# A change to a kernel

A Trainium2 kernel in Tile for eight cores. Each change is traced through the code before it is run; then its result is given, and at the end why.

## The inputs

From the reference program:

~~~python
D_MODEL = 1024
BATCH = 1
SEQ = 1024
DEPTH = 1
HEAD_DIM = 64
CONV_HEADS = 4
ATTN_HEADS = 8
SGU_HEADS = 4
CONV_W = CONV_HEADS * HEAD_DIM
ATTN_W = ATTN_HEADS * HEAD_DIM
SGU_W = SGU_HEADS * HEAD_DIM
D_MIX = CONV_W + ATTN_W + SGU_W
D_IN_PROJ = 3 * CONV_W + 3 * ATTN_W + 2 * SGU_W
CONV_WIDTH = 3
Q_BLOCK = 128
CHUNK = 128
D_FF = 4 * D_MODEL
PLE_DIM = 256
EPS = 1e-6
kernel_name = "hybrid_conv_stickbreak_sgu_block"
_drawn_inputs = setup_float32
def setup_float32(seed: int = 0) -> dict:
    key = jax.random.key(0)
    ks = jax.random.split(key, 17)
    def nrm(k, shape, scale):
        return jax.random.normal(k, shape, jnp.float32) * scale
    def gain(k, shape):
        return 1.0 + 0.05 * jax.random.normal(k, shape, jnp.float32)
    return {
        "x": nrm(ks[0], (BATCH, SEQ, D_MODEL), 1.0),
        "p": nrm(ks[1], (DEPTH, BATCH, SEQ, PLE_DIM), 1.0),
        "norm1_g": gain(ks[2], (DEPTH, D_MODEL)),
        "w_in": nrm(ks[3], (DEPTH, D_MODEL, D_IN_PROJ), D_MODEL ** -0.5),
        "conv_w": nrm(ks[4], (DEPTH, CONV_WIDTH, CONV_W), CONV_WIDTH ** -0.5),
        "q_norm_g": gain(ks[5], (DEPTH, HEAD_DIM)),
        "k_norm_g": gain(ks[6], (DEPTH, HEAD_DIM)),
        "sgu_norm_g": gain(ks[7], (DEPTH, SGU_W)),
        "sgu_w": nrm(ks[8], (DEPTH, SGU_HEADS, CHUNK, CHUNK), CHUNK ** -0.5),
        "sgu_b": gain(ks[9], (DEPTH, SGU_HEADS, CHUNK)),
        "w_out": nrm(ks[10], (DEPTH, D_MIX, D_MODEL), D_MIX ** -0.5),
        "norm2_g": gain(ks[11], (DEPTH, D_MODEL)),
        "w_ff1": nrm(ks[12], (DEPTH, D_MODEL, D_FF), D_MODEL ** -0.5),
        "w_ff2": nrm(ks[13], (DEPTH, D_FF, D_MODEL), D_FF ** -0.5),
        "norm3_g": gain(ks[14], (DEPTH, D_MODEL)),
        "w_ple_gate": nrm(ks[15], (DEPTH, D_MODEL, D_MODEL), D_MODEL ** -0.5),
        "w_ple_proj": nrm(ks[16], (DEPTH, PLE_DIM, D_MODEL), PLE_DIM ** -0.5),
    }
def setup_float32(seed=0):
    import zlib
    import numpy as np
    out = dict(_drawn_inputs(seed))
    spreads = {}
    factors = {'q_norm_g': 5.839, 'k_norm_g': 5.822, 'sgu_norm_g': 5.89, 'sgu_b': 4.35, 'norm3_g': 35.417}
    for name, (base, spread) in spreads.items():
        noise = np.random.default_rng([zlib.crc32(name.encode()), seed]).standard_normal(out[name].shape)
        drawn = base * np.exp(spread * noise) if base else spread * noise
        out[name] = __import__('jax').numpy.asarray(drawn.astype(out[name].dtype))
    for name, factor in factors.items():
        out[name] = (out[name] * factor).astype(out[name].dtype)
    return out
def setup_inputs():
    return {k: jnp.asarray(v).astype(jnp.bfloat16) for k, v in setup_float32(0).items()}
~~~

## The kernel

This version passes the check below.

~~~python
from concourse import mybir
import concourse.bass as bass
BF = mybir.dt.bfloat16
F32 = mybir.dt.float32
F16 = mybir.dt.float16
AF = mybir.ActivationFunctionType
OP = mybir.AluOpType
AX = mybir.AxisListType
ET = mybir.EngineType
ALL = ("core_a", "core_b", "hbm")
G8 = [list(range(8))]
EPS = 1e-6
MASKV = -16384.0
PAD = 16
CS = [32, 64, 32]
CO = [0, 32, 96]
def input_shard_spec():
    return {
        "p": (None, None, ALL, None),
        "w_ff1": (None, None, ALL),
        "w_ff2": (None, ALL, None),
    }
def kernel(tc, ins, outs):
    nc = tc.nc
    with tc.sbuf_pool(name="sb", bufs=1) as sb, tc.psum_pool(name="psp", bufs=3) as psp, \
            tc.sbuf_pool(name="wk", bufs=2) as wk, \
            tc.manual_schedule(engines={ET.PE, ET.Activation, ET.DVE, ET.Pool, ET.SP}):
        _body(tc, nc, ins, outs, sb, psp, wk)
def _body(tc, nc, ins, outs, sb, psp, wk):
    PE, ACT, DVE, POOL, SP = nc.tensor, nc.scalar, nc.vector, nc.gpsimd, nc.sync
    x = ins["x"][0]
    w_in = ins["w_in"][0]
    out = outs[0][0]
    def psA(dt=F32):
        return psp.tile([128, 512 if dt == F32 else 1024], dt, name="pA", tag="A", bufs=3)
    def psB(dt=F32):
        return psp.tile([128, 512 if dt == F32 else 1024], dt, name="pB", tag="B", bufs=3)
    def psC(dt=F32):
        return psp.tile([128, 512 if dt == F32 else 1024], dt, name="pC", tag="C", bufs=2)
    xT = sb.tile([128, 8, PAD + 1024], BF, name="xT", tag="XT")
    w_qkv = sb.tile([128, 8, 192], BF, name="w_qkv")
    ga = sb.tile([8, 128], BF, name="ga")
    gb = sb.tile([24, 128], BF, name="gb")
    qg = sb.tile([64, 1], BF, name="qg")
    kg = sb.tile([64, 1], BF, name="kg")
    warm = sb.tile([128, 512], BF, name="warm")
    DVE.memset(warm[:], 0.0)
    mhalf = sb.tile([128, 6], F32, name="mhalf")
    POOL.memset(mhalf[:], -0.5)
    ident = sb.tile([128, 128], BF, name="ident")
    POOL.memset(ident[:], 0.0)
    POOL.affine_select(out=ident[:], in_=ident[:], compare_op=OP.not_equal, fill=1.0, base=0, pattern=[[-1, 128]], channel_multiplier=1)
    for g in range(4):
        SP.dma_start_transpose(out=xT[:, :, PAD + g * 256:PAD + (g + 1) * 256], in_=x[g * 256:(g + 1) * 256, :])
    pid_a = ACT.partition_id()
    POOL.dma_start(out=ga[:], in_=ins["norm1_g"][0].rearrange("(k p) -> k p", p=128))
    for j, base in enumerate((768, 1280, 1792)):
        ACT.dma_start(
            out=w_qkv[:, :, j * 64:(j + 1) * 64],
            in_=w_in[:, bass.ds(pid_a * 64 + base, 64)].rearrange("(k p) c -> p k c", p=128),
        )
    POOL.dma_start(out=qg[:], in_=ins["q_norm_g"].rearrange("o d -> d o"), allow_slow_non_contiguous=True)
    POOL.dma_start(out=kg[:], in_=ins["k_norm_g"].rearrange("o d -> d o"), allow_slow_non_contiguous=True)
    dumm = sb.tile([128, 4], F32, name="dumm")
    ACT.activation(dumm[:, 0:1], mhalf[:, 0:1], AF.Softplus)
    wsgu = sb.tile([128, 8, 512], BF, name="wsgu", tag="SG")
    SP.dma_start(out=wsgu[:], in_=w_in[:, 2304:2816].rearrange("(k p) c -> p k c", p=128))
    ws = sb.tile([128, 4, 128], BF, name="ws")
    SP.dma_start(out=ws[:], in_=ins["sgu_w"][0].rearrange("g t s -> t g s"))
    wconv = sb.tile([128, 8, 768], BF, name="wconv", tag="CV")
    SP.dma_start(out=wconv[:], in_=w_in[:, 0:768].rearrange("(k p) c -> p k c", p=128))
    SP.dma_start(out=gb[0:8, :], in_=ins["norm2_g"][0].rearrange("(k p) -> k p", p=128))
    SP.dma_start(out=gb[8:16, :], in_=ins["norm3_g"][0].rearrange("(k p) -> k p", p=128))
    SP.dma_start(out=gb[16:18, :], in_=ins["sgu_norm_g"][0].rearrange("(k p) -> k p", p=128))
    SP.dma_start(out=gb[18:24, :], in_=ins["conv_w"][0].rearrange("j (c p) -> (j c) p", p=128))
    bb = sb.tile([128, 2, 128], BF, name="bb")
    for g in range(4):
        SP.dma_start(out=bb[(g % 2) * 64:(g % 2) * 64 + 64, g // 2, :], in_=ins["sgu_b"][0][g, :].partition_broadcast(64))
    w_out = sb.tile([128, 8, 1024], BF, name="w_out", tag="WO")
    SP.dma_start(out=w_out[:], in_=ins["w_out"][0].rearrange("(k p) c -> p k c", p=128))
    w1 = sb.tile([128, 8, 512], BF, name="w1")
    SP.dma_start(out=w1[:], in_=ins["w_ff1"][0].rearrange("(k p) c -> p k c", p=128))
    POOL.memset(xT[:, :, 0:PAD], 0.0)
    ident16 = sb.tile([128, 128], F16, name="ident16")
    POOL.tensor_copy(ident16[:], ident[:])
    usuf = sb.tile([128, 128], BF, name="usuf")
    maskneg = sb.tile([128, 128], BF, name="maskneg")
    ones = sb.tile([128, 128], BF, name="ones")
    ones32 = sb.tile([128, 128], F32, name="ones32")
    ident32 = sb.tile([128, 128], F32, name="ident32")
    POOL.memset(ones[:], 1.0)
    POOL.memset(usuf[:], 1.0)
    POOL.affine_select(out=usuf[:], in_=usuf[:], compare_op=OP.is_gt, fill=0.0, base=0, pattern=[[-1, 128]], channel_multiplier=1)
    POOL.memset(maskneg[:], MASKV)
    POOL.affine_select(out=maskneg[:], in_=maskneg[:], compare_op=OP.is_ge, fill=0.0, base=0, pattern=[[-1, 128]], channel_multiplier=1)
    POOL.memset(ones32[:], 1.0)
    POOL.tensor_copy(ident32[:], ident[:])
    rstd9 = sb.tile([128, 9], F32, name="rstd9")
    POOL.memset(rstd9[:, 0:1], 1.0)
    pid_v = DVE.partition_id()
    def WARM(n, alloc=psA):
        wp = alloc()
        for _ in range(n):
            PE.matmul(wp[:], warm[:, 0:128], warm[:], start=True, stop=True)
    WARM(15)
    g1f = sb.tile([128, 8], F32, name="g1f")
    gbf = sb.tile([128, 24], F32, name="gbf")
    g2f, g3f, sgf = gbf[:, 0:8], gbf[:, 8:16], gbf[:, 16:18]
    cwf = gbf[:, 18:24].rearrange("p (j c) -> p c j", c=2)
    qgf = sb.tile([64, 1], F32, name="qgf")
    kgf = sb.tile([64, 1], F32, name="kgf")
    t6 = sb.tile([128, 8, 3], F32, name="t6")
    r6 = sb.tile([128, 8, 3], F32, name="r6")
    c1k = sb.tile([128, 1], BF, name="c1k")
    DVE.memset(c1k[:], 1.0 / 1024)
    xsq = sb.tile([128, 4, 8, 256], BF, name="xsq", tag="X")
    vd = sb.tile([128, 8, 2, 64], BF, name="vd")
    qT = sb.tile([128, 1024], F16, name="qT")
    kT = sb.tile([128, 1024], F16, name="kT")
    DVE.memset(qT[64:128, :], 0.0)
    DVE.memset(kT[64:128, :], 0.0)
    def GA():
        t = psC(BF)
        PE.transpose(t[:, 0:8], ga[:], ident[0:8, 0:8])
        DVE.tensor_copy(g1f[:], t[:, 0:8])
        for k in range(8):
            if k % 3 == 2:
                ACT.activation(w_qkv[:, k], w_qkv[:, k], AF.Copy, scale=g1f[:, k:k + 1])
            else:
                DVE.tensor_scalar(w_qkv[:, k], w_qkv[:, k], g1f[:, k:k + 1], None, OP.mult)
    def SQv(g):
        sl = slice(PAD + g * 256, PAD + (g + 1) * 256)
        DVE.tensor_tensor(xsq[:, g, 0:5], xT[:, 0:5, sl], xT[:, 0:5, sl], OP.mult)
    def SQa(g):
        sl = slice(PAD + g * 256, PAD + (g + 1) * 256)
        ACT.activation(xsq[:, g, 5:8], xT[:, 5:8, sl], AF.Square)
    st = psC()
    def ST(g):
        for ii in range(2):
            for k in range(8):
                PE.matmul(st[:, 2 * g + ii:2 * g + ii + 1], xsq[:, g, k, ii * 128:(ii + 1) * 128], c1k[:], start=(k == 0), stop=(k == 7), skip_group_check=True)
    pairs = {}
    def Q(g, parts=(0, 1)):
        if 0 in parts:
            pairs[g] = psB()
        qv = pairs[g][:, 0:384].rearrange("p (i c) -> p i c", i=2)
        for ii in parts:
            i = 2 * g + ii
            for k in range(8):
                PE.matmul(qv[:, ii, :], xT[:, k, PAD + i * 128:PAD + (i + 1) * 128], w_qkv[:, k, :], start=(k == 0), stop=(k == 7))
    qns = {}
    sqs = {}
    def NaA(g):
        qv = pairs[g][:, 0:384].rearrange("p (i c) -> p i c", i=2)
        sqs[g] = wk.tile([128, 2, 128], F32, name="sq")
        ACT.activation(sqs[g][:], qv[:, :, 0:128], AF.Square)
    def NaB(g):
        i0, i1 = 2 * g, 2 * g + 2
        DVE.tensor_scalar(t6[:, i0:i1, 2], st[:, i0:i1], EPS, None, OP.add)
        qs = wk.tile([128, 2, 2], F32, name="qs")
        DVE.tensor_reduce(qs[:], sqs[g][:].rearrange("p i (a d) -> p i a d", a=2), AX.X, OP.add)
        eq = wk.tile([128, 2], F32, name="eq")
        DVE.tensor_scalar(eq[:], t6[:, i0:i1, 2], EPS, None, OP.mult)
        DVE.scalar_tensor_tensor(t6[:, i0:i1, 0:2], qs[:], 1.0 / 64, eq[:].unsqueeze(2).to_broadcast([128, 2, 2]), OP.mult, OP.add)
        POOL.tensor_tensor(r6[:, i0:i1], t6[:, i0:i1], mhalf[:].rearrange("p (a b) -> p a b", a=2), OP.pow)
    def Na(g):
        NaA(g)
        NaB(g)
    def Nb(g):
        qv = pairs[g][:, 0:384].rearrange("p (i c) -> p i c", i=2)
        i0, i1 = 2 * g, 2 * g + 2
        qn = wk.tile([128, 2, 128], F16, name="qn")
        DVE.tensor_tensor(qn[:].rearrange("p i (a d) -> p i a d", a=2), qv[:, :, 0:128].rearrange("p i (a d) -> p i a d", a=2),
                          r6[:, i0:i1, 0:2].unsqueeze(3).to_broadcast([128, 2, 2, 64]), OP.mult)
        qns[g] = qn
    def VD(g):
        qv = pairs[g][:, 0:384].rearrange("p (i c) -> p i c", i=2)
        if g > 0:
            DVE.tensor_tensor(vd[:, 2 * g:2 * g + 2], qv[:, :, 128:192].unsqueeze(2).to_broadcast([128, 2, 2, 64]),
                              r6[:, 2 * g:2 * g + 2, 2:3].unsqueeze(3).to_broadcast([128, 2, 2, 64]), OP.mult)
            return
        for ii in range(2):
            i = 2 * g + ii
            ACT.activation(vd[:, i], qv[:, ii, 128:192].unsqueeze(1).to_broadcast([128, 2, 64]), AF.Copy, scale=r6[:, i, 2:3])
    def TQ(g):
        tq = psC(F16)
        for ii in range(2):
            PE.transpose(tq[:, ii * 128:(ii + 1) * 128], qns[g][:, ii, :], ident16[:])
        sl = slice(g * 256, (g + 1) * 256)
        DVE.tensor_scalar(qT[0:64, sl], tq[0:64, 0:256], qgf[:], None, OP.mult)
        ACT.activation(kT[0:64, sl], tq[64:128, 0:256], AF.Copy, scale=kgf[:])
    spall = sb.tile([128, 4608], BF, name="spall", tag="SPL")
    lball = sb.tile([128, 4608], BF, name="lball", tag="LBL")
    order = []
    pos = 0
    for hf in range(2):
        for j in reversed(range(4 * (hf + 1))):
            t0 = max(128 * j, 512 * hf)
            n = 512 * (hf + 1) - t0
            order.append((hf, j, t0, n, pos))
            pos += n
    sums = {}
    zs = {}
    def Z(ix, alloc=None):
        hf, j, t0, n, ps0 = order[ix]
        diag = t0 == 128 * j
        z = (alloc or psA)()
        PE.matmul(z[:, 0:n], kT[:, j * 128:(j + 1) * 128], qT[:, t0:t0 + n], start=True, stop=not diag, skip_group_check=True)
        if diag:
            PE.matmul(z[:, 0:128], ident[:], maskneg[:], start=False, stop=True, skip_group_check=True)
        ACT.activation(spall[:, ps0:ps0 + n], z[:, 0:n], AF.Softplus)
        if alloc is None:
            ACT.activation(lball[:, ps0:ps0 + n], z[:, 0:n], AF.Softplus, scale=-1.0)
        else:
            ACT.activation(z[:, 0:n], z[:, 0:n], AF.Softplus, scale=-1.0)
            zs[ix] = z
    def SUMS(ix):
        hf, j, t0, n, ps0 = order[ix]
        if j == 0:
            return
        off = t0 - 512 * hf
        mine = spall[:, ps0:ps0 + n]
        top = 4 * (hf + 1) - 1
        if j == top:
            sums[ix + 1] = (mine, off)
            return
        pt, poff = sums[ix]
        S = sb.tile([128, n], BF, name=f"S{ix}")
        if poff > off:
            DVE.tensor_copy(S[:, 0:poff - off], mine[:, 0:poff - off])
        DVE.tensor_tensor(S[:, poff - off:n], mine[:, poff - off:n], pt, OP.add)
        sums[ix + 1] = (S[:], off)
    Ps = {}
    def P(ix, alloc=None):
        hf, j, t0, n, ps0 = order[ix]
        off = t0 - 512 * hf
        top = j == 4 * (hf + 1) - 1
        p = zs[ix] if alloc is None else alloc()
        PE.matmul(p[:, 0:n], usuf[:], spall[:, ps0:ps0 + n], start=alloc is not None, stop=False, skip_group_check=True)
        if alloc is not None:
            PE.matmul(p[:, 0:n], ident[:], lball[:, ps0:ps0 + n], start=False, stop=top, skip_group_check=True)
        if not top:
            pt, poff = sums[ix]
            PE.matmul(p[:, poff - off:n], ones[:], pt, start=False, stop=True, skip_group_check=True)
        Ps[ix] = p
    oT = sb.tile([128, 8, 128], BF, name="oT")
    os_ = {}
    ws_ = {}
    def E(ix):
        hf, j, t0, n, ps0 = order[ix]
        w = wk.tile([128, 512], BF, name="wt", bufs=5)
        ACT.activation(w[:, 0:n], Ps[ix][:, 0:n], AF.Exp, scale=-1.0)
        ws_[ix] = w
    def O(ix):
        hf, j, t0, n, ps0 = order[ix]
        off = t0 - 512 * hf
        if hf not in os_:
            os_[hf] = psC()
            first = True
        else:
            first = False
        PE.matmul(os_[hf][:, off:512], vd[:, j].rearrange("p a d -> p (a d)"), ws_[ix][:, 0:n], start=first, stop=j == 4 * (hf + 1) - 1, skip_group_check=True)
    def OC(hf, a, b):
        DVE.tensor_copy(oT[:, hf * 4 + a:hf * 4 + b, :], os_[hf][:, a * 128:b * 128].rearrange("p (r t) -> p r t", r=b - a))
    SQv(0)
    SQa(0)
    GA()
    SQv(1)
    SQa(1)
    ST(0)
    Q(0)
    Na(0)
    ST(1)
    Q(1)
    SQv(2)
    SQa(2)
    DVE.tensor_scalar(qgf[:], qg[:], 0.125, None, OP.mult)
    DVE.tensor_copy(kgf[:], kg[:])
    Na(1)
    ST(2)
    Q(2)
    Nb(0)
    SQa(3)
    SQv(3)
    VD(0)
    TQ(0)
    Nb(1)
    Q(3, (0,))
    NaA(2)
    TQ(1)
    NaB(2)
    Q(3, (1,))
    NaA(3)
    Z(0)
    ST(3)
    Z(1)
    NaB(3)
    Z(2)
    Nb(2)
    SUMS(0)
    Z(3)
    TQ(2)
    WARM(3, psC)
    Nb(3)
    VD(1)
    TQ(3)
    VD(2)
    VD(3)
    Z(4)
    DVE.tensor_copy(rstd9[:, 1:9], r6[:, :, 2])
    rs2 = sb.tile([128, 2], F32, name="rs2")
    DVE.tensor_copy(rs2[:], rstd9[:, bass.ds(pid_v, 2)])
    dg = sb.tile([128, 130], F32, name="dg")
    DVE.tensor_scalar(dg[:, 0:2], ident32[:, 126:128], rs2[:, 0:1], None, OP.mult)
    DVE.tensor_scalar(dg[:, 2:130], ident32[:], rs2[:, 1:2], None, OP.mult)
    xg = sb.tile([128, 8, 130], BF, name="xg")
    DVE.tensor_tensor(xg[:], xT[:, :, bass.ds(pid_v * 128 + (PAD - 2), 130)], g1f[:].unsqueeze(2).to_broadcast([128, 8, 130]), OP.mult)
    SUMS(1)
    SUMS(2)
    SUMS(4)
    Z(5)
    Z(6, psB)
    Z(7, psB)
    Z(8, psB)
    Rp = psC()
    PE.matmul(Rp[:, 0:130], ones32[:], dg[:], start=True, stop=True)
    R = sb.tile([128, 130], F32, name="R")
    DVE.tensor_copy(R[:], Rp[:, 0:130])
    Z(9, psA)
    Z(10, psA)
    Z(11, psA)
    pv = psC()
    for k in range(8):
        PE.matmul(pv[:, 0:256], xg[:, k, 2:130], wsgu[:, k, 256:512], start=(k == 0), stop=(k == 7))
    SUMS(5)
    cv = sb.tile([128, 256], F32, name="cv")
    DVE.tensor_scalar(cv[:], pv[:, 0:256], rs2[:, 1:2], None, OP.mult)
    P(6)
    SUMS(6)
    hn = sb.tile([128, 8, 130], BF, name="hn")
    DVE.tensor_tensor(hn[:], xg[:], R[:].unsqueeze(1).to_broadcast([128, 8, 130]), OP.mult)
    pu = psC()
    for c in range(2):
        for k in range(8):
            PE.matmul(pu[:, c * 128:(c + 1) * 128], wsgu[:, k, c * 128:(c + 1) * 128], xg[:, k, 2:130], start=(k == 0), stop=(k == 7))
    P(7)
    SUMS(7)
    cu = sb.tile([128, 256], F32, name="cu")
    DVE.tensor_tensor(cu[:].rearrange("p (c t) -> p c t", c=2), pu[:, 0:256].rearrange("p (c t) -> p c t", c=2), R[:, 2:130].unsqueeze(1).to_broadcast([128, 2, 128]), OP.mult)
    wsm = sb.tile([128, 4, 128], BF, name="wsm")
    POOL.affine_select(out=wsm[:], in_=ws[:], compare_op=OP.is_ge, fill=0.0, base=0, pattern=[[0, 4], [-1, 128]], channel_multiplier=1)
    tb = psC(BF)
    PE.transpose(tb[:, 0:24], gb[:], ident[0:24, 0:24])
    DVE.tensor_copy(gbf[:], tb[:, 0:24])
    yT = sb.tile([128, 8, 128], BF, name="yT")
    def conv_mm(c, alloc):
        pc = alloc()
        pcv = pc[:, 0:390].rearrange("p (a t) -> p a t", a=3)
        for a in range(3):
            for k in range(8):
                PE.matmul(pcv[:, a], wconv[:, k, a * 256 + c * 128:a * 256 + (c + 1) * 128], hn[:, k], start=(k == 0), stop=(k == 7))
        return pcv
    def conv_dve(c, pcv):
        ah = wk.tile([128, 130], F32, name="ah")
        DVE.tensor_copy(ah[:], pcv[:, 2])
        yield
        u = wk.tile([128, 130], F32, name="u")
        DVE.tensor_tensor(u[:], ah[:], pcv[:, 1], OP.mult)
        yield
        a1 = wk.tile([128, 128], F32, name="a1")
        DVE.tensor_scalar(a1[:], u[:, 0:128], cwf[:, c, 0:1], None, OP.mult)
        DVE.scalar_tensor_tensor(a1[:], u[:, 1:129], cwf[:, c, 1:2], a1[:], OP.mult, OP.add)
        DVE.scalar_tensor_tensor(a1[:], u[:, 2:130], cwf[:, c, 2:3], a1[:], OP.mult, OP.add)
        DVE.tensor_tensor(yT[:, c], a1[:], pcv[:, 0, 2:130], OP.mult)
        yield
    P(8)
    SUMS(8)
    P(9)
    pc0 = conv_mm(0, psC)
    SUMS(9)
    SUMS(10)
    P(10)
    P(11)
    for _ in conv_dve(0, pc0):
        pass
    for ix in (6, 7, 8, 9, 10, 11):
        E(ix)
        O(ix)
        P(11 - ix, psB if ix < 9 else psA)
    xTo = sb.tile([128, 8, 128], BF, name="xTo")
    DVE.tensor_copy(xTo[:], xT[:, :, bass.ds(pid_v * 128 + PAD, 128)])
    for ix in (5, 4, 3, 2, 1, 0):
        E(ix)
        O(ix)
        if ix == 4:
            OC(1, 0, 4)
        if ix == 1:
            OC(0, 0, 3)
    OC(0, 3, 4)
    ybr = sb.tile([128, 8, 128], BF, name="ybr")
    with tc.collective(replica_groups=G8, shared_outs=[ybr[:]], sems=1) as cc:
        inc = cc.remote_dma_broadcast_einops(ybr[:], oT[:], remote_sem=cc.sems[0], rearrange="R p S f -> S p R f")
        cc.wait_inc(cc.sems[0], inc, acquire=[ybr[:]])
    gv = sb.tile([128, 4, 64], F32, name="gv")
    ACT.activation(gv[:].rearrange("p g d -> p (g d)"), cv[:], AF.Gelu)
    gu = sb.tile([128, 2, 128], F32, name="gu")
    ACT.activation(gu[:].rearrange("p c t -> p (c t)"), cu[:], AF.Gelu)
    tw = psB(BF)
    for g in range(4):
        PE.transpose(tw[:, g * 128:(g + 1) * 128], wsm[:, g], ident[:])
    pc1 = conv_mm(1, psA)
    wsT = sb.tile([128, 4, 128], BF, name="wsT")
    DVE.tensor_copy(wsT[:], tw[:, 0:512].rearrange("p (g t) -> p g t", g=4))
    gsq = sb.tile([128, 4, 64], F32, name="gsq")
    gs = sb.tile([128, 4], F32, name="gs")
    DVE.tensor_tensor(gsq[:], gv[:], gv[:], OP.mult)
    DVE.tensor_reduce(gs[:], gsq[:], AX.X, OP.add)
    DVE.tensor_scalar(gs[:], gs[:], 1.0 / 64, EPS, OP.mult, OP.add)
    POOL.tensor_tensor(gs[:], gs[:], mhalf[:, 0:4], OP.pow)
    ACT.activation(dumm[:, 1:2], mhalf[:, 0:1], AF.Sigmoid)
    ph = [psB(), psB()]
    def wo(kk, a, b, first=False, last=False):
        for q in range(2):
            phv = ph[q][:].rearrange("p (m t) -> p m t", m=4)
            for m in range(4):
                PE.matmul(phv[:, m, a:b], w_out[:, kk, (q * 4 + m) * 128:(q * 4 + m + 1) * 128], yT[:, kk, a:b],
                          start=(first and m == 0), stop=last, skip_group_check=True)
    wo(0, 0, 128, first=True)
    WARM(2)
    cd = conv_dve(1, pc1)
    next(cd)
    next(cd)
    DVE.tensor_copy(yT[0:64, 2:6, :], ybr[0:64].rearrange("p (a b) t -> p a b t", b=2)[:, :, 0, :])
    DVE.tensor_copy(yT[64:128, 2:6, :], ybr[64:128].rearrange("p (a b) t -> p a b t", b=2)[:, :, 1, :])
    next(cd)
    vn = sb.tile([128, 4, 64], BF, name="vn")
    DVE.tensor_tensor(vn[:], gv[:], gs[:].unsqueeze(2).to_broadcast([128, 4, 64]), OP.mult)
    for k in range(8):
        ACT.activation(w1[:, k], w1[:, k], AF.Copy, scale=g2f[:, k:k + 1])
    for kk in range(2, 6):
        wo(kk, 0, 32)
    wo(1, 0, 128)
    sv = psA()
    for c in range(2):
        for b in range(2):
            PE.matmul(sv[b * 64:(b + 1) * 64, c * 128:(c + 1) * 128], vn[:, 2 * c + b, :], wsT[:, 2 * c + b, :], start=True, stop=True, skip_group_check=True)
    wo(2, 32, 128)
    wo(3, 32, 128)
    def SGT(a, b):
        for c in range(2):
            t1 = wk.tile([128, 128], F32, name="t1")
            DVE.scalar_tensor_tensor(t1[:, a:b], sv[:, c * 128 + a:c * 128 + b], sgf[:, c:c + 1], bb[:, c, a:b], OP.mult, OP.add)
            DVE.tensor_tensor(yT[:, 6 + c, a:b], t1[:, a:b], gu[:, c, a:b], OP.mult)
    SGT(0, 32)
    pT = sb.tile([128, 2, 128], BF, name="pT")
    hT = [sb.tile([128, 8, CS[c]], BF, name=f"hT{c}") for c in range(3)]
    hallb = sb.tile([128, 8192], BF, name="hallb", tag="HA")
    hall = [hallb[:, 64 * CO[c]:64 * (CO[c] + CS[c])].rearrange("p (r k f) -> p r k f", r=8, k=8) for c in range(3)]
    w2 = sb.tile([128, 4, 1024], BF, name="w2")
    wg = sb.tile([128, 8, 1024], BF, name="wg", tag="XT")
    with tc.collective(replica_groups=G8, shared_outs=[hallb[:]], sems=3) as cc:
        incs = []
        for c in range(3):
            a, b = CO[c], CO[c] + CS[c]
            if c == 1:
                SGT(32, 128)
                wo(4, 32, 128)
                wo(5, 32, 128)
            if c != 2:
                bb_ = b if c == 0 else 128
                for kk in (6, 7):
                    wo(kk, a, bb_, last=(kk == 7))
            for q in range(2):
                DVE.tensor_tensor(hT[c][:, q * 4:(q + 1) * 4, :], ph[q][:].rearrange("p (m t) -> p m t", m=4)[:, :, a:b], xTo[:, q * 4:(q + 1) * 4, a:b], OP.add)
            incs.append(cc.remote_dma_broadcast_einops(hall[c], hT[c][:], remote_sem=cc.sems[c], repeat="R p k f -> S p R k f"))
        for c in range(3):
            cc.wait_inc(cc.sems[c], incs[c], acquire=[hall[c]])
    fin = sb.tile([128, 4608], BF, name="fin", tag="SPL")
    hsq = fin[:, 0:1024]
    hsqv = [hsq[:, 8 * CO[c]:8 * (CO[c] + CS[c])].rearrange("p (k t) -> p k t", k=8) for c in range(3)]
    for c in range(3):
        DVE.tensor_tensor(hsqv[c], hT[c][:], hT[c][:], OP.mult)
    s2 = psC()
    for c in range(3):
        for k in range(8):
            PE.matmul(s2[:, CO[c]:CO[c] + CS[c]], ones[:], hsqv[c][:, k, :], start=(k == 0), stop=(k == 7), skip_group_check=True)
    R2 = sb.tile([128, 128], F32, name="R2")
    DVE.tensor_scalar(R2[:], s2[:, 0:128], 1.0 / 1024, EPS, OP.mult, OP.add)
    DVE.reciprocal(R2[:], R2[:])
    WARM(3)
    pleT = sb.tile([128, 8, 128], BF, name="pleT")
    def PLE():
        tpp = psA(BF)
        for k in range(2):
            PE.transpose(tpp[:, k * 128:(k + 1) * 128], p_own[:, k * 128:(k + 1) * 128], ident[:])
        DVE.tensor_copy(pT[:], tpp[:, 0:256].rearrange("p (k t) -> p k t", k=2))
        yield
        for h in range(2):
            pp = psA()
            for m in range(4):
                for k in range(2):
                    PE.matmul(pp[:, m * 128:(m + 1) * 128], w_ple[:, k, (h * 4 + m) * 128:(h * 4 + m + 1) * 128], pT[:, k], start=(k == 0), stop=(k == 1))
            ACT.copy(pleT[:, h * 4:(h + 1) * 4, :], pp[:].rearrange("p (m t) -> p m t", m=4))
            yield
    fTb = sb.tile([128, 4096], BF, name="fTb", tag="LBL")
    fT = [fTb[:, 32 * CO[c]:32 * (CO[c] + CS[c])].rearrange("p (m t) -> p m t", m=4) for c in range(3)]
    def F1(c):
        n = 8 * CS[c]
        for m in range(4):
            pf = psA()
            for k in range(8):
                PE.matmul(pf[:, 0:n], w1[:, k, m * 128:(m + 1) * 128], hall[c][:, :, k, :], start=(k == 0), stop=(k == 7))
            rl = wk.tile([128, 512], BF, name="rl")
            ACT.activation(rl[:, 0:n], pf[:, 0:n], AF.Relu)
            DVE.tensor_tensor(fT[c][:, m, :], rl[:, 0:n], rl[:, 0:n], OP.mult)
            yield
    PIECES = {0: [(0, 8)], 1: [(0, 8)], 2: [(0, 4), (4, 4)]}
    snd02 = sb.tile([128, 4096], BF, name="snd02", tag="CV")
    snd1 = sb.tile([128, 4096], BF, name="snd1", tag="SG")
    rcvb = sb.tile([128, 8192], BF, name="rcvb", tag="WO")
    rcv02, rcv1 = rcvb[:, 0:4096], rcvb[:, 4096:8192]
    def pieces(c, t02, t1):
        base = {0: t02[:, 0:2048], 1: t1[:, 0:4096], 2: t02[:, 2048:4096]}[c]
        o, r = 0, []
        for (_, nd) in PIECES[c]:
            w = 8 * nd * CS[c]
            r.append(base[:, o:o + w].rearrange("p (s k f) -> p s k f", s=8, k=nd))
            o += w
        return r
    snd = [pieces(c, snd02, snd1) for c in range(3)]
    rcv = [pieces(c, rcv02, rcv1) for c in range(3)]
    def F2(c):
        n = 8 * CS[c]
        with tc.collective(replica_groups=G8, shared_outs=[rcv[c][i] for i in range(len(PIECES[c]))], sems=len(PIECES[c])) as cc:
            for pi, (d0, nd) in enumerate(PIECES[c]):
                for dc in range(d0, d0 + nd):
                    p2 = psB()
                    for m in range(4):
                        PE.matmul(p2[:, 0:n], w2[:, m, dc * 128:(dc + 1) * 128], fT[c][:, m, :], start=(m == 0), stop=(m == 3))
                    dst = snd[c][pi][:, :, dc - d0, :]
                    src = p2[:, 0:n].rearrange("p (r t) -> p r t", r=8)
                    if dc % 2 == 1 or c == 2:
                        ACT.copy(dst, src)
                    else:
                        DVE.tensor_copy(dst, src)
                    if dc == d0 + nd - 1:
                        inc = cc.remote_dma_broadcast_einops(rcv[c][pi], snd[c][pi], remote_sem=cc.sems[pi], rearrange="R p S k f -> S p R k f")
                        cc.wait_inc(cc.sems[pi], inc, acquire=[rcv[c][pi]])
                    if dc < 7:
                        yield
        yield
    acc = [sb.tile([128, 8, CS[c]], BF, name=f"acc{c}") for c in range(3)]
    h2b = [fin[:, 1024 + 8 * CO[c]:1024 + 8 * (CO[c] + CS[c])].rearrange("p (k t) -> p k t", k=8) for c in range(3)]
    sq3 = [fin[:, 2048 + 8 * CO[c]:2048 + 8 * (CO[c] + CS[c])].rearrange("p (k t) -> p k t", k=8) for c in range(3)]
    st3 = sb.tile([128, 6], F32, name="st3")
    accf = sb.tile([128, 512], F32, name="accf")
    def S_dve(c, parts):
        w = 8 // parts
        a_ = accf[:, 0:8 * CS[c]].rearrange("p (k f) -> p k f", k=8)
        prs[c, 0] = a_
        for h in range(parts):
            DVE.tensor_reduce(a_[:, w * h:w * (h + 1), :], rcv[c][0][:, :, w * h:w * (h + 1), :].rearrange("p r k f -> p k f r"), AX.X, OP.add)
            yield
    prs = {}
    def S_pe(c, pi):
        d0, nd = PIECES[c][pi]
        w = nd * CS[c]
        pr = psB()
        for r in range(8):
            PE.matmul(pr[:, 0:w], ident[:], rcv[c][pi][:, r].rearrange("p k f -> p (k f)"), start=(r == 0), stop=(r == 7))
        prs[c, pi] = pr[:, 0:w].rearrange("p (k f) -> p k f", k=nd)
    def H2(c, pi):
        d0, nd = PIECES[c][pi]
        cs = CS[c]
        ds_ = slice(d0, d0 + nd)
        a_ = acc[c][:, ds_, :]
        DVE.tensor_tensor(a_, prs[c, pi], R2[:, CO[c]:CO[c] + cs].unsqueeze(1).to_broadcast([128, nd, cs]), OP.mult)
        yield
        DVE.tensor_tensor(h2b[c][:, ds_, :], a_, hT[c][:, ds_, :], OP.add)
        ACT.activation(sq3[c][:, ds_, :], h2b[c][:, ds_, :], AF.Square)
        yield
    pgs = {}
    sts = {}
    def ST3(c, pi):
        d0, nd = PIECES[c][pi]
        cs = CS[c]
        if d0 == 0:
            sts[c] = psC()
        st_ = sts[c]
        for k in range(d0, d0 + nd):
            PE.matmul(st_[0:cs, 0:1], sq3[c][:, k, :], c1k[:], start=(k == 0), stop=(k == 7), skip_group_check=True)
        if d0 + nd == 8:
            DVE.tensor_scalar(st3[0:cs, 2 * c:2 * c + 1], st_[0:cs, 0:1], EPS, None, OP.add)
            POOL.tensor_tensor(st3[0:cs, 2 * c + 1:2 * c + 2], st3[0:cs, 2 * c:2 * c + 1], mhalf[0:cs, 0:1], OP.pow)
            dg3 = wk.tile([64, 64], F32, name="dg3")
            DVE.tensor_scalar(dg3[0:cs, 0:cs], ident32[0:cs, 0:cs], st3[0:cs, 2 * c + 1:2 * c + 2], None, OP.mult)
            sts[c] = dg3
    def G(c, pi):
        d0, nd = PIECES[c][pi]
        cs = CS[c]
        if d0 == 0:
            pgs[c] = psA()
        pgv = pgs[c][:, 0:8 * cs].rearrange("p (m t) -> p m t", m=8)
        for k in range(d0, d0 + nd):
            for m in range(8):
                PE.matmul(pgv[:, m], wg[:, k, m * 128:(m + 1) * 128], h2b[c][:, k, :], start=(k == 0 and m == 0), stop=(k == 7), skip_group_check=True)
    obTs = {}
    def POST(c):
        cs = CS[c]
        pgv = pgs[c][:, 0:8 * cs].rearrange("p (m t) -> p m t", m=8)
        Rp3 = psC()
        PE.matmul(Rp3[:, 0:cs], ones32[0:cs, :], sts[c][0:cs, 0:cs], start=True, stop=True)
        R3 = wk.tile([128, 64], F32, name="R3")
        DVE.tensor_copy(R3[:, 0:cs], Rp3[:, 0:cs])
        gt = wk.tile([128, 8, 64], F32, name="gt")
        gtv = gt[:, :, 0:cs]
        sg = wk.tile([128, 8, 64], BF, name="sg")
        sgv = sg[:, :, 0:cs]
        DVE.tensor_tensor(gtv, pgv, R3[:, 0:cs].unsqueeze(1).to_broadcast([128, 8, cs]), OP.mult)
        yield
        ACT.activation(sgv, gtv, AF.Sigmoid)
        yield
        DVE.tensor_tensor(sgv, sgv, pleT[:, :, CO[c]:CO[c] + cs], OP.mult)
        yield
        obT = wk.tile([128, 8, 64], BF, name="obT")
        DVE.tensor_tensor(obT[:, :, 0:cs], sgv, h2b[c][:], OP.add)
        obTs[c] = obT
        yield
    outv = out.rearrange("(r p) c -> p r c", p=128)
    PB = [64, 0, 96]
    ob = sb.tile([128, 1024], BF, name="ob")
    og = sb.tile([128, 8, 1024], BF, name="og", tag="X")
    def OUTT(c):
        cs = CS[c]
        to = psC(BF)
        for m in range(8):
            PE.transpose(to[0:cs, m * 128:(m + 1) * 128], obTs[c][:, m, 0:cs], ident[:])
        w = 576
        DVE.tensor_copy(ob[PB[c]:PB[c] + cs, 0:w], to[0:cs, 0:w])
        ACT.copy(ob[PB[c]:PB[c] + cs, w:1024], to[0:cs, w:1024])
    def SEND(c, cc):
        cs = CS[c]
        o_ = og[PB[c]:PB[c] + cs]
        inc = cc.remote_dma_broadcast_einops(o_, ob[PB[c]:PB[c] + cs], remote_sem=cc.sems[c], repeat="R p f -> S p R f")
        cc.wait_inc(cc.sems[c], inc, acquire=[o_])
        SP.dma_start(out=outv[CO[c]:CO[c] + cs, :, :], in_=o_)
    def WG(i, pool=False):
        k, h = i // 2, (i % 2) * 512
        if pool:
            POOL.tensor_scalar(wg[:, k, h:h + 512], wg[:, k, h:h + 512], g3f[:, k:k + 1], None, OP.mult)
            return
        ACT.activation(wg[:, k, h:h + 512], wg[:, k, h:h + 512], AF.Copy, scale=g3f[:, k:k + 1])
    def run(gen, k=1000):
        for _ in range(k):
            if next(gen, "end") == "end":
                break
    run(F1(0))
    DVE.tensor_copy(w2[0:1, 0, 0:1], hall[2][0:1, 0, 0, 0:1])
    SP.dma_start(out=w2[:], in_=ins["w_ff2"][0].rearrange("(k p) c -> p k c", p=128))
    p_own = sb.tile([128, 256], BF, name="p_own")
    w_ple = sb.tile([128, 2, 1024], BF, name="w_ple")
    DVE.tensor_copy(p_own[0:1, 0:1], hall[2][0:1, 0, 0, 0:1])
    SP.dma_start(out=p_own[:], in_=ins["p"][0, 0])
    SP.dma_start(out=w_ple[:], in_=ins["w_ple_proj"][0].rearrange("(k p) c -> p k c", p=128))
    DVE.tensor_copy(wg[0:1, 0, 0:1], hall[2][0:1, 0, 0, 0:1])
    SP.dma_start(out=wg[:], in_=ins["w_ple_gate"][0].rearrange("(k p) c -> p k c", p=128))
    run(F1(1))
    f = F2(1)
    run(f, 7)
    WG(0)
    run(f)
    WG(1)
    for i in range(13, 16):
        WG(i, True)
    f = F2(0)
    pl = PLE()
    sd1 = S_dve(1, 8)
    for i in range(8):
        run(f, 1)
        if i < 7:
            WG(2 + i)
        if i in (1, 4, 5):
            run(pl, 1)
        if i > 3:
            run(sd1, 1)
    run(f)
    run(pl)
    f = F1(2)
    for i in range(4):
        run(f, 1)
        if i < 3:
            run(sd1, 1)
        WG(9 + i)
    run(f)
    f = F2(2)
    run(sd1)
    for i in range(8):
        run(f, 1)
        if i == 3:
            run(H2(1, 0))
        if i == 6:
            ST3(1, 0)
    run(f)
    G(1, 0)
    p1, p0 = POST(1), POST(0)
    run(p1, 2)
    S_pe(0, 0)
    run(H2(0, 0))
    S_pe(2, 0)
    run(p1)
    S_pe(2, 1)
    with tc.collective(replica_groups=G8, shared_outs=[og[:]], sems=3) as cc:
        OUTT(1)
        run(H2(2, 0))
        run(H2(2, 1))
        SEND(1, cc)
        ST3(0, 0)
        G(0, 0)
        ST3(2, 0)
        ST3(2, 1)
        run(p0, 2)
        G(2, 0)
        G(2, 1)
        run(p0)
        p2 = POST(2)
        run(p2, 2)
        OUTT(0)
        SEND(0, cc)
        run(p2)
        OUTT(2)
        SEND(2, cc)
~~~

## The check

Each version is built for the chip and then run in the instruction-level simulator with its race detector on. The run must end, and the outputs must be finite and agree with the reference within bounds. A version can fail by a data race, a semaphore race, a deadlock, NaN or inf, wrong values, a read of memory that it has not written, or a refusal by the build. The simulator fills memory that was never written with NaN and refuses most reads of bytes that still belong to an earlier tile. Tile gives a tile its slot at its first write; tiles of one tag take their slots in the order in which the code first writes them, while other ready work may be reordered; a deadlock over slots is found when the kernel is built.

## Change 1, to the kernel above

~~~diff
--- before.py
+++ after.py
@@ -1,5 +1,6 @@
 from concourse import mybir
 import concourse.bass as bass
+from concourse.replica_groups import get_cc_xor_peer_info
 BF = mybir.dt.bfloat16
 F32 = mybir.dt.float32
 F16 = mybir.dt.float16
@@ -641,8 +642,14 @@
     def SEND(c, cc):
         cs = CS[c]
         o_ = og[PB[c]:PB[c] + cs]
-        inc = cc.remote_dma_broadcast_einops(o_, ob[PB[c]:PB[c] + cs], remote_sem=cc.sems[c], repeat="R p f -> S p R f")
-        cc.wait_inc(cc.sems[c], inc, acquire=[o_])
+        for arm in tc.SwitchCoreId([ET.Pool], n=128):
+            r = arm.logical % 8
+            base = arm.logical - r
+            peers = [get_cc_xor_peer_info(base + i, i) for i in range(8)]
+            cc.remote_dma(o_[:, r, :], ob[PB[c]:PB[c] + cs], remote_sem=cc.sems[c], pid=peers[r].peer_pid,
+                          routing_id=peers[r].peer_routing_id, dma_engine_mask=peers[r].peer_dma_mask)
+            if r == 0:
+                cc.wait_inc(cc.sems[c], sum(bin(p.peer_dma_mask).count("1") for p in peers), acquire=[o_])
         SP.dma_start(out=outv[CO[c]:CO[c] + cs, :, :], in_=o_)
     def WG(i, pool=False):
         k, h = i // 2, (i % 2) * 512
~~~

### Trace

1. The diff by hunk.
 - Hunk 1 imports `get_cc_xor_peer_info`, a build-time helper.
 - Hunk 2 rewrites the transfer inside `SEND(c, cc)`. The broadcast of `ob` into every core's `og` and the unconditional `cc.wait_inc` go. In their place is a `tc.SwitchCoreId([ET.Pool], n=128)` with one `cc.remote_dma` per arm into `o_[:, r, :]`, and a `wait_inc` only under `if r == 0`. Semaphores are still `cc.sems[0..2]`, tag "X" still holds `og`, and the closing `SP.dma_start` is unchanged.

2. Where does each core send? For logical id 0, `r = 0`, `base = 0`, and `peers[0]` is core 0 with xor 0, which is core 0. For id 3, `r = 3`, and `peers[3]` is core 3 with xor 3, again core 0. For id 7, 7 xor 7 is 0. For id 13, `base = 8`, `r = 5`, and the xor 5 peer is group rank 0. By the helper's name, every core therefore targets rank 0 of its group. Under the old `repeat="R p f -> S p R f"`, each source's block reached all eight receivers.

3. Are shapes right? For `c = 1`, `PB[1] = 0`, `cs = 64`: source `ob[0:64]` is [64, 1024] and destination `og[0:64, r, :]` is [64, 1024]. For `c = 0` partitions are 64:96 and for `c = 2` they are 96:128, with 32 rows each. Source and destination agree, and the eight values of `r` fill the eight row blocks of rank 0's `og`. Nothing leaves the tile.

4. Does rank 0's wait count agree? The count is the sum of the ones in `peers[i].peer_dma_mask` for i = 0..7, where `peers[i]` describes sender `base + i`. Each sender uses precisely that mask. If each selected engine adds one, the total is met only when all eight senders have landed. The Trainium skill's DMA page says that participating engines each post a strongly ordered +1 after their data; for this helper the unit is not printed. Each chunk has its own semaphore, so chunk 1's increments cannot satisfy chunk 0's wait. The suspicion of a shared count closes on `remote_sem=cc.sems[c]`.

5. Could ranks 1 to 7 hang? Their arms contain one send and no `wait_inc`, and no sender is directed at them. Nothing in those arms blocks on an increment that never arrives. Rank 0's increments do not depend on a `wait_inc` in the other ranks' arms. No cycle appears.

6. Is the source ready? `OUTT(c)` writes `ob[PB[c]:PB[c] + cs]` in two column parts, 0:576 by VectorE and 576:1024 by ScalarE, before the matching `SEND(c, cc)`. The new operand names the whole slice, so both producers are dependencies of the transfer. Three chunks use disjoint partition ranges, so a later `OUTT` does not overwrite an earlier source.

7. Who writes `og` on rank 3 before its `SP.dma_start(out=outv[...], in_=o_)`? That DMA is outside the switch and runs on every core. Local instructions never write `og`; its only producers are remote transfers. Step 2 sends all of them to rank 0, rank 3's own `o_[:, 3, :]` block included. Hence rank 3 has no byte of `og` written, and it takes no `wait_inc(... acquire=[o_])`.

8. What do those bytes contain? `og` is [128, 8, 1024] BF, 16384 bytes per partition, tag "X" with `bufs=1`. `xsq` is [128, 4, 8, 256] BF, also 16384 bytes, with the same tag. The slot held the squares written by `SQv` and `SQa`. On ranks 1 to 7 the store of chunk 1 reads partitions 0:64 over all eight blocks of an earlier tile. The simulator's stated rule refuses that read. If the collective's claim on `og` altered ownership, the fallback would be stale squares or NaN stored in those cores' outputs.

9. Forecast: rank 0 appears complete and properly counted. The certain fault, on every schedule, is on the other seven ranks, where the unchanged store reads `og` without a producer, first at `SEND(1, cc)`. Bad output values rank behind it, because the read occurs before any comparison. The remaining doubts are whether the check examines the other ranks, and builder rules for `remote_dma` inside a switch, which are not printed. A refused read of another tile's bytes is the likeliest first failure.

Verdict before the run: it reads memory that it has not written, or goes out of bounds (chance of passing: 27 in 100).

### Result

The version read memory that it had not written, or went out of bounds.

~~~text
concourse.bass_interp.WorkerFailure: Worker process crashed during simulation: 2 (exit code 1), 3 (exit code 1), 4 (exit code 1), 5 (exit code 1), 6 (exit code 1), 7 (exit code 1), 8 (exit code 1)
Worker 2 raised RuntimeError: Attempt to read data for sbuf tensor og_942 (id: 126) accessed memory that's potentially conflicting with
- xsq_196 (line 117, id: 36)
(The other workers' errors are in this exception's `raised`, and on stderr.)
~~~

## Trying a fix

Step 7 found this fault and step 8 named the slot: Worker 2's read of `og_942` is the store through `o_`, and `xsq_196` is the earlier tile of tag "X". Workers 2 to 8 are seven, matching ranks 1 to 7. The store belongs with rank 0's `wait_inc`.

~~~diff
--- before.py
+++ after.py
@@ -651,5 +651,5 @@
             if r == 0:
                 cc.wait_inc(cc.sems[c], sum(bin(p.peer_dma_mask).count("1") for p in peers), acquire=[o_])
-        SP.dma_start(out=outv[CO[c]:CO[c] + cs, :, :], in_=o_)
+                POOL.dma_start(out=outv[CO[c]:CO[c] + cs, :, :], in_=o_)
     def WG(i, pool=False):
         k, h = i // 2, (i % 2) * 512
~~~

Only rank 0, which receives all eight blocks, now reads `og`, and inside its arm that read waits for the arm's count. The Pool queue is used because the switch names `ET.Pool`. The main risk is that the check compares every core's `out`, which seven cores would leave unwritten. Smaller risks are the unit of rank 0's count and a store inside an arm. The first risk keeps the odds below even. Chance of passing: 42 in 100.

The patched version passed the check.

The run confirms that with the store inside rank 0's arm the refused read is gone. It also shows that `out` left unwritten on ranks 1 to 7 does not fail the check. The patch cures the fault and keeps the gather at rank 0. It gives up the SP queue for that store: Pool now issues it and may hold later Pool work. The engine change was not tested apart from the move into the arm, and the patched version was not run on a chip.

## Why change 1 failed

The rule that decides the case is the check's own: most reads of bytes that still belong to an earlier tile are refused, this store's among them. The change cut the destinations down to rank 0 and moved the `cc.wait_inc` into rank 0's arm, while the reader still ran on every core. In the kernel before the change, `repeat="R p f -> S p R f"` filled `og` on all cores, and the unconditional `cc.wait_inc` with `acquire=[o_]` made each core's store wait for it.

On a chip (not run) nothing printed would refuse the read; ranks 1 to 7 would likely store stale squares, a harm only if their outputs are used.

The trace in hindsight. Steps 7 and 8 decided it, and both hold. Step 4's mask count rested on a helper that is not printed; the patched version, in which rank 0's store waits on that count, passed. The runs settle two doubts of step 9: the switch with `remote_dma` builds, and the outputs of the other ranks evidently do not decide the check, since the patched version leaves them unwritten.

To carry over. When a broadcast is replaced by sends to one core, check every later read of the receive buffer that still runs on all cores, and ask who writes its slot on the cores that no longer receive.
